# A change to a kernel

A Trainium2 kernel in Tile. Each change is traced through the code before it is run; then its result is given, and at the end why.

## The inputs

From the reference program:

~~~python
D_MODEL = 1024
BATCH = 1
SEQ = 4096
DEPTH = 1
CHUNK = 64
N_MIXERS = 2
N_POOL_LAYERS = (DEPTH + N_MIXERS - 1) // N_MIXERS
N_GLA_LAYERS = DEPTH // N_MIXERS
POOL_WIDTH = D_MODEL
POOL_WINDOWS = (2, 4, 8, 16)
POOL_GROUPS = len(POOL_WINDOWS)
POOL_GROUP_DIM = POOL_WIDTH // POOL_GROUPS
GLA_HEADS = 4
GLA_KEY_WIDTH = D_MODEL // 2
GLA_VALUE_WIDTH = D_MODEL
GLA_HEAD_K = GLA_KEY_WIDTH // GLA_HEADS
GLA_HEAD_V = GLA_VALUE_WIDTH // GLA_HEADS
GLA_GATE_RANK = 16
GLA_GATE_NORMALIZER = 16.0
GLA_IN_WIDTH = 2 * GLA_KEY_WIDTH + 2 * GLA_VALUE_WIDTH + GLA_GATE_RANK
RMS_EPS = 1e-6
kernel_name = "hybrid_pool_gla_streaming_trunk"
_drawn_inputs = setup_inputs
def setup_inputs(seed: int = 0) -> dict:
    key = jax.random.key(seed)
    ks = jax.random.split(key, 16)
    nrm = jax.random.normal
    f32 = jnp.float32
    NP, NG = N_POOL_LAYERS, N_GLA_LAYERS
    return {
        "x": nrm(ks[0], (BATCH, SEQ, D_MODEL), f32),
        "norm_w": 1.0 + 0.02 * nrm(ks[1], (DEPTH, D_MODEL), f32),
        "pool_in_w": nrm(ks[2], (NP, D_MODEL, 2 * POOL_WIDTH), f32) * D_MODEL ** -0.5,
        "pool_group_w": nrm(ks[3], (NP, POOL_GROUPS, POOL_GROUP_DIM, POOL_GROUP_DIM), f32) * POOL_GROUP_DIM ** -0.5,
        "pool_group_b": 0.02 * nrm(ks[4], (NP, POOL_GROUPS, POOL_GROUP_DIM), f32),
        "pool_scale": 1.0 + 0.1 * nrm(ks[5], (NP, POOL_WIDTH), f32),
        "pool_out_w": nrm(ks[6], (NP, POOL_WIDTH, D_MODEL), f32) * POOL_WIDTH ** -0.5,
        "gla_in_w": nrm(ks[7], (NG, D_MODEL, GLA_IN_WIDTH), f32) * D_MODEL ** -0.5,
        "gla_gk_w": nrm(ks[8], (NG, GLA_GATE_RANK, GLA_KEY_WIDTH), f32) * GLA_GATE_RANK ** -0.5,
        "gla_gk_b": 0.02 * nrm(ks[9], (NG, GLA_KEY_WIDTH), f32),
        "gla_head_norm_w": 1.0 + 0.02 * nrm(ks[10], (NG, GLA_HEAD_V), f32),
        "gla_out_w": nrm(ks[11], (NG, GLA_VALUE_WIDTH, D_MODEL), f32) * GLA_VALUE_WIDTH ** -0.5,
        "final_norm_w": 1.0 + 0.02 * nrm(ks[12], (D_MODEL,), f32),
    }
def setup_inputs(seed=0):
    import zlib
    import numpy as np
    out = dict(_drawn_inputs(seed))
    spreads = {}
    factors = {'norm_w': 3.958, 'pool_group_b': 5.392, 'final_norm_w': 2.888}
    for name, (base, spread) in spreads.items():
        noise = np.random.default_rng([zlib.crc32(name.encode()), seed]).standard_normal(out[name].shape)
        drawn = base * np.exp(spread * noise) if base else spread * noise
        out[name] = __import__('jax').numpy.asarray(drawn.astype(out[name].dtype))
    for name, factor in factors.items():
        out[name] = (out[name] * factor).astype(out[name].dtype)
    return out
~~~

## The kernel

This version passes the check below.

~~~python
from collections import deque
from contextlib import ExitStack
import numpy as np
import concourse.bass as bass
import concourse.tile as tile
from concourse import mybir
from concourse._compat import with_exitstack
F32 = mybir.dt.float32
F32R = mybir.dt.float32r
AF = mybir.ActivationFunctionType
ALU = mybir.AluOpType
P = 128
D = 1024
S = 4096
H = 512
TB = 1024
NB = S // TB
NK = D // P
TO = 512
NBO = S // TO
TH = TO // 2
HIST = 16
NS = 11
NV = 8
EPS = 1e-6
P1, P2, P3, P4, P5, P6, P7 = range(1, 8)
ORDER_IN = (P1, P2, P6, P7, P5, P4, P3)
ORDER_OUT = (P1, P7, P6, P2, P5, P4, P3)
class Slots:
    clock = 0
    def __init__(self, tiles):
        self.free = deque((0, t) for t in tiles)
        self.used = {}
    def age(self):
        return self.free[0][0] if self.free else float("inf")
    def take(self, view):
        _, t = self.free.popleft()
        ap = view(t)
        self.used[id(ap)] = (ap, t)
        return ap
    def give(self, ap):
        _, t = self.used.pop(id(ap))
        Slots.clock += 1
        self.free.append((Slots.clock, t))
@with_exitstack
def kernel_body(
    ctx: ExitStack,
    tc: tile.TileContext,
    x: bass.AP,
    xt: bass.AP,
    in_w: bass.AP,
    wut: bass.AP,
    group_w: bass.AP,
    cols: bass.AP,
    inv_count: bass.AP,
    eye: bass.AP,
    out_w: bass.AP,
    final_w: bass.AP,
    out: bass.AP,
):
    nc = tc.nc
    const = ctx.enter_context(tc.tile_pool(name="const", bufs=1))
    mem = ctx.enter_context(tc.tile_pool(name="mem", bufs=1))
    small = ctx.enter_context(tc.tile_pool(name="small", bufs=2))
    psum = ctx.enter_context(tc.tile_pool(name="psum", bufs=1, space=bass.MemoryType.PSUM))
    dram = ctx.enter_context(tc.tile_pool(name="dram", bufs=1, space=bass.MemoryType.DRAM))
    banks = [psum.tile([P, H], F32, tag=f"bank{i}", name=f"bank{i}") for i in range(8)]
    def new_w(i):
        return [
            mem.tile([P, 2, 2, H], F32R, tag=f"w{i}_{h}", name=f"w{i}_{h}") for h in range(2)
        ]
    w = {i: new_w(i) for i in (P1, P2, P6, P7)}
    ops = [mem.tile([P, 4 * H], F32R, tag=f"op{i}", name=f"op{i}") for i in range(4)]
    st = Slots([mem.tile([P, D], F32, tag=f"st{i}", name=f"st{i}") for i in range(NS)])
    vt = Slots(
        [mem.tile([P, 2 * (HIST + H)], F32, tag=f"vt{i}", name=f"vt{i}") for i in range(NV)]
    )
    def unused_w(*products):
        tiles = [
            mem.tile([P, 4 * H], F32, tag=f"w{i}_{h}", name=f"early{i}_{h}")
            for i in products for h in range(2)
        ]
        return Slots([t[:, j * D : (j + 1) * D] for t in tiles for j in range(2)])
    early, early5 = unused_w(P4, P3), unused_w(P5)
    keep = [3]
    def take(pattern="p (a b) -> p a b", pool=None, **sizes):
        sizes = sizes or {"a": 2}
        if pool is None:
            spare = len(vt.free) > keep[0] or not st.free
            pool = vt if spare and vt.age() < st.age() else st
        return pool.take(lambda t: t[:, 0:D].rearrange(pattern, **sizes))
    def take_v():
        return vt.take(lambda t: t.rearrange("p (a b) -> p a b", a=2))
    def give(ap):
        next(p for p in (st, vt, early, early5) if id(ap) in p.used).give(ap)
    def add(dst, a, b):
        nc.vector.tensor_tensor(out=dst, in0=a, in1=b, op=ALU.add)
    def sub(dst, a, b):
        nc.vector.tensor_tensor(out=dst, in0=a, in1=b, op=ALU.subtract)
    def mul(dst, a, b):
        nc.vector.tensor_tensor(out=dst, in0=a, in1=b, op=ALU.mult)
    def copy(dst, src, func=AF.Copy):
        nc.scalar.activation(dst, src, func)
    def split(dst, src):
        copy(dst[:, 0], src)
        sub(dst[:, 1], src, dst[:, 0].bitcast(F32))
    colt = const.tile([P, 24], F32, name="colt")
    norm_c = [colt[:, k : k + 1] for k in range(NK)]
    bias_c = [colt[:, 8 + k : 9 + k] for k in range(NK)]
    scale_c = [colt[:, 16 + k : 17 + k] for k in range(NK)]
    invt = const.tile([P, 4, HIST], F32, name="invt")
    tails = const.tile([P, 2, 2, HIST], F32, name="tails")
    wvd = [dram.tile([P, 2, H], F32, name=f"wvd{k}") for k in range(4)]
    wbd = {
        i: [dram.tile([P, 2, H], F32, name=f"wbd{i}_{h}") for h in range(2)]
        for i in range(P1, P7 + 1)
    }
    wod = {
        i: [dram.tile([P, 2, H], F32, name=f"wod{i}_{h}") for h in range(2)]
        for i in range(P1, P7 + 1)
    }
    sd = [
        {
            i: [dram.tile([P, 2, H], F32, name=f"sd{b}_{i}_{h}") for h in range(2)]
            for i in (P1, P2, P7, P4)
        }
        for b in range(NB)
    ]
    yd = [dram.tile([P, NK, TO], F32, name=f"yd{b}") for b in range(NBO)]
    rd = [[dram.tile([1, H], F32, name=f"rd{b}_{t}") for t in range(2)] for b in range(NB)]
    def rsqrt(dst, tmp, ms):
        nc.scalar.activation(tmp, ms, AF.Sqrt)
        nc.vector.reciprocal(out=dst, in_=tmp)
        mul(tmp, dst, ms)
        mul(tmp, tmp, dst)
        nc.vector.tensor_scalar(
            out=tmp, in0=tmp, scalar1=-0.5, scalar2=1.5, op0=ALU.mult, op1=ALU.add
        )
        mul(dst, dst, tmp)
    def load_rows(mat, k, c):
        u = take()
        nc.sync.dma_start(
            out=u, in_=mat[k * P : (k + 2) * P, c : c + H].rearrange("(t p) c -> p t c", p=P)
        )
        return u
    def copy_scaled(dst, u, c):
        nc.scalar.activation(dst[:, 0], u, AF.Copy, scale=c)
        nc.vector.scalar_tensor_tensor(
            out=dst[:, 1], in0=u, scalar=c, in1=dst[:, 0].bitcast(F32),
            op0=ALU.mult, op1=ALU.subtract,
        )
    def scale_rows(u, cs):
        for j in range(2):
            nc.scalar.activation(u[:, j], u[:, j], AF.Copy, scale=cs[j])
    def split_scaled(dst, u, cs):
        for j in range(2):
            copy_scaled(dst[:, :, j], u[:, j], cs[j])
    def combine(b11, b21, b12, b22):
        sub(b12, b22, b12)
        add(b11, b12, b11)
        sub(b21, b21, b11)
        t1 = take()
        sub(t1, b22, b11)
        return {P6: b11, P7: b12, P5: t1, P4: b21, P3: b22}
    def pair(cs, h, kh):
        k = 4 * kh + 2 * h
        return cs[k : k + 2]
    def store_weights(dst, h, b11, b21, b12, b22):
        nc.sync.dma_start(out=dst[P1][h], in_=b11)
        nc.sync.dma_start(out=dst[P2][h], in_=b21)
        for i, u in combine(b11, b21, b12, b22).items():
            nc.sync.dma_start(out=dst[i][h], in_=u)
            give(u)
    def make_wb(h):
        g0 = load_rows(in_w, 2 * h, D + H)
        g1 = load_rows(in_w, 4 + 2 * h, D + H)
        v0, v1 = take(), take()
        nc.sync.dma_start(out=v0, in_=wvd[h])
        nc.sync.dma_start(out=v1, in_=wvd[2 + h])
        scale_rows(g0, pair(norm_c, h, 0))
        scale_rows(g1, pair(norm_c, h, 1))
        store_weights(wbd, h, g0, g1, v0, v1)
    def make_wo(h):
        us = {}
        for n in range(2):
            for kh in range(2):
                us[kh, n] = load_rows(out_w, 4 * kh + 2 * h, n * H)
                scale_rows(us[kh, n], pair(scale_c, h, kh))
        store_weights(wod, h, us[0, 0], us[1, 0], us[0, 1], us[1, 1])
    def load_w(src, i):
        for h in range(2):
            u = take()
            nc.sync.dma_start(out=u, in_=src[i][h])
            split(w[i][h], u)
            give(u)
    def load_group_w(q):
        g = take("p (t c) -> p t c", early, t=4)
        for j in range(2):
            c = slice(2 * j, 2 * j + 2)
            nc.sync.dma_start(
                out=g[:, c, :], in_=group_w[2 * q + j].rearrange("(t p) c -> p t c", p=P)
            )
        return g
    def load_wut(q, k, pool):
        r = take("p (k t c) -> p k t c", pool, k=2, t=4)
        nc.sync.dma_start(out=r, in_=wut[q, k : k + 2].rearrange("k p t c -> p k t c"))
        return r
    def fold(q, k, g, r, ps2, o):
        for kk in range(2):
            for j in range(2):
                for t in range(2):
                    mm = nc.tensor.matmul(
                        ps2[kk][:, j * 256 : (j + 1) * 256],
                        r[:, kk, 2 * j + t, :],
                        g[:, 2 * j + t, :],
                        start=(t == 0),
                        stop=(t == 1),
                    )
            with tc.high_priority():
                nc.scalar.activation(o[:, kk], ps2[kk], AF.Copy, scale=norm_c[k + kk])
        give(r)
        return mm
    sums, held = {}, {}
    def load_row(b, half, j, pool=None):
        row = b * TB + (1 - half) * H
        rows = x[row : row + H, :].rearrange("(p j) d -> p j d", j=4)
        u = take("p (a b) -> p a b", pool, a=1)
        nc.sync.dma_start(out=u[:, 0], in_=rows[:, j, :])
        held[b, half, j] = u
    def square_row(b, half, j):
        if j == 0:
            sums[b, half] = small.tile([P, 4], F32, tag="ss", name=f"ss{b}_{half}")
        u = held.pop((b, half, j))
        nc.scalar.activation(
            u[:, 0], u[:, 0], AF.Square, accum_out=sums[b, half][:, j : j + 1]
        )
        give(u)
    def stats(b, half):
        ms = small.tile([P, 4], F32, tag="ms", name=f"ms{b}_{half}")
        nc.vector.tensor_scalar(
            out=ms, in0=sums[b, half], scalar1=1.0 / D, scalar2=EPS, op0=ALU.mult, op1=ALU.add
        )
        tmp = small.tile([P, 4], F32, tag="tmp", name=f"tmp{b}_{half}")
        rs = small.tile([P, 4], F32, tag="rs", name=f"rs{b}_{half}")
        rsqrt(rs, tmp, ms)
        return rs
    def store_rs(b, half, rs):
        nc.sync.dma_start(out=rd[b][half][0].rearrange("(p j) -> p j", j=4), in_=rs)
    def spread_rs(half, rs, after):
        hl = small.tile([P, 2, 4], F32R, tag="hl", name=f"hl{half}")
        split(hl, rs)
        r = w[P7][0]
        for s in range(2):
            nc.vector.tensor_tensor(
                out=r[:, s, 0].rearrange("p (a j) -> p a j", j=4),
                in0=ident.rearrange("p a b -> p (a b)")[:, 0:P].unsqueeze(2).to_broadcast([P, P, 4]),
                in1=hl[:, s].bitcast(F32).unsqueeze(1).to_broadcast([P, P, 4]),
                op=ALU.mult,
            )
        with tc.issue_after(after):
            for s in range(2):
                nc.tensor.matmul(
                    banks[7], ones, r[:, s, 0], start=s == 0, stop=s == 1, skip_group_check=True
                )
        if half == 0:
            rstd[0] = take()
        copy(rstd[0][:, half], banks[7])
    rstd = {}
    def load_rstd(b, half):
        if half == 0:
            rstd[b] = take()
        nc.sync.dma_start(out=rstd[b][:, half], in_=rd[b][half][0].partition_broadcast(P))
    def normalize(b, half, u):
        mul(u, u, rstd[b][:, half].unsqueeze(1).to_broadcast([P, 2, H]))
    xs = [{} for _ in range(NB)]
    turn = [0]
    def next_op(pattern, **sizes):
        t = ops[turn[0] % 4]
        turn[0] += 1
        return t.rearrange(pattern, **sizes)
    def split_halves(us, saved=None):
        ts = []
        for h, u in enumerate(us):
            t = next_op("p (s a b) -> p s a b", s=2, a=2)
            split(t, u)
            if saved is not None:
                nc.scalar.dma_start(out=saved[h], in_=u)
            ts.append(t)
        return ts
    def load_x(b, half, kh):
        us = []
        for h in range(2):
            u = take()
            k = 4 * kh + 2 * h
            nc.sync.dma_start(out=u, in_=xt[2 * b + 1 - half, :, k : k + 2, :])
            us.append(u)
        return us
    def load_saved(b, i):
        us = []
        for h in range(2):
            u = take()
            nc.sync.dma_start(out=u, in_=sd[b][i][h])
            us.append(u)
        return us
    def load_in(q, b, i):
        s = xs[b]
        if i == P1:
            s["11"] = load_saved(b, P1) if q else load_x(b, 0, 0)
        elif i == P2:
            s["12"] = load_saved(b, P2) if q else load_x(b, 0, 1)
        elif i == P6:
            s["21"] = load_saved(b, P7) if q else load_x(b, 1, 0)
            s["22"] = load_saved(b, P4) if q else load_x(b, 1, 1)
    def form_in(q, b, i):
        s = xs[b]
        if i in (P1, P2):
            if q == 0 and b > 0:
                for u in s["11" if i == P1 else "12"]:
                    normalize(b, 0, u)
        elif i == P6:
            s["2"] = [take(pool=early if q == 0 and b == 0 else None) for _ in range(2)]
            for h in range(2):
                if q == 0:
                    sub(s["21"][h], s["11"][h], s["21"][h])
                sub(s["2"][h], s["22"][h], s["21"][h])
        elif i == P5:
            for h in range(2):
                add(s["11"][h], s["2"][h], s["11"][h])
            for u in s.pop("2"):
                give(u)
    def normalize_a2(b):
        for h in range(2):
            normalize(b, 1, xs[b]["21"][h])
            normalize(b, 1, xs[b]["22"][h])
        if b > 0:
            give(rstd.pop(b))
    def split_in(q, b, i):
        s = xs[b]
        key = {P1: "11", P2: "12", P6: "2", P7: "21", P5: "11", P4: "22", P3: "12"}[i]
        raw = q == 0 and b == 0
        unsaved = q == 1 or raw and i in (P1, P2)
        t = split_halves(s[key], None if unsaved else sd[b].get(i))
        if i == P6 and not raw:
            form_s4(b)
        if i not in (P1, P2, P6):
            for u in s.pop(key):
                give(u)
        return t
    def form_s4(b):
        for u, s2 in zip(xs[b]["12"], xs[b]["2"]):
            sub(u, u, s2)
    last_mm = [None]
    def mm3(ps, lt, r, start, stop):
        for n, (a, b) in enumerate(((lt[0], r[0]), (lt[0], r[1]), (lt[1], r[0]))):
            last_mm[0] = nc.tensor.matmul(
                ps, a, b, start=start and n == 0, stop=stop and n == 2, skip_group_check=True
            )
    bank_of = {P1: "x", P2: "x", P6: "y", P5: "y", P3: "y", P7: "v", P4: "v"}
    def product_in(i, t, sets, by_bank):
        ps = sets[bank_of[i]]
        halves = [(h, ct) for h in range(2) for ct in range(4)]
        if by_bank:
            halves = [(h, ct) for ct in range(4) for h in range(2)]
        for h, ct in halves:
            c = slice(ct * P, (ct + 1) * P)
            for kk in range(2):
                mm3(
                    ps[ct],
                    (w[i][h][:, 0, kk, c], w[i][h][:, 1, kk, c]),
                    (t[h][:, 0, kk], t[h][:, 1, kk]),
                    i in (P1, P7) and h == 0 and kk == 0,
                    h == 1 and kk == 1,
                )
    def product_out(i, t, sets):
        ps = sets[bank_of[i]]
        for j in range(2):
            c = slice(j * P, (j + 1) * P)
            for k in range(4):
                wk = w[i][k // 2]
                mm3(
                    ps[j],
                    (t[:, 0, k, c], t[:, 1, k, c]),
                    (wk[:, 0, k % 2], wk[:, 1, k % 2]),
                    i in (P1, P7) and k == 0,
                    k == 3,
                )
    def pool(b, q, half, vs, sgs):
        first = b == 0 and half == 1
        last = b == NB - 1 and half == 0
        end = HIST + H
        for g in range(2):
            grp = 2 * q + g
            win = 2 << grp
            v, sg = vs[g], sgs[g]
            if first:
                nc.vector.memset(v[:, :, 0:HIST], 0.0)
                if win == 2:
                    copy(v[:, :, HIST - 1 : HIST], v[:, :, HIST : HIST + 1])
            else:
                copy(v[:, :, 0:HIST], tails[:, g])
            if not last:
                copy(tails[:, g], v[:, :, H:])
            s = take_v()
            at = HIST
            if win == 2:
                sub(s[:, :, at:], v[:, :, at - 1 : end - 1], v[:, :, at:])
            else:
                lo = HIST - (win - 2)
                add(s[:, :, lo:], v[:, :, lo:end], v[:, :, lo - 1 : end - 1])
                n = 2
                while n < win:
                    lo = HIST - (win - 2 * n)
                    size = end - lo
                    a = at - HIST + lo
                    add(s[:, :, a - n : a - n + size], s[:, :, a : a + size],
                        s[:, :, a - n : a - n + size])
                    at -= n
                    n *= 2
                if first:
                    mul(
                        s[:, :, at : at + HIST], s[:, :, at : at + HIST],
                        invt[:, grp].unsqueeze(1).to_broadcast([P, 2, HIST]),
                    )
                nc.vector.scalar_tensor_tensor(
                    out=s[:, :, at : at + H], in0=s[:, :, at : at + H], scalar=1.0 / win,
                    in1=v[:, :, HIST:], op0=ALU.mult, op1=ALU.subtract,
                )
            for j in range(2):
                nc.vector.scalar_tensor_tensor(
                    out=sg[:, j], in0=s[:, j, at : at + H], scalar=bias_c[2 * grp + j],
                    in1=sg[:, j], op0=ALU.add, op1=ALU.mult,
                )
            nc.sync.dma_start(
                out=yd[2 * b + 1 - half][:, 2 * grp : 2 * grp + 2, :], in_=sg
            )
            give(v)
            give(s)
            give(sg)
    ev = {}
    def cells(us, lo=0):
        return [us[c // 2][:, c % 2, lo:] for c in range(4)]
    def evict_in(b, q, i, sets):
        ps = sets[bank_of[i]]
        raw = q == 0 and b == 0
        if i == P1:
            if raw:
                ev["21"] = [take() for _ in range(2)]
                for c, u in enumerate(cells(ev["21"])):
                    copy(u, ps[c])
            else:
                for c in range(4):
                    copy(sets["y"][c], ps[c])
        elif i == P2:
            ev["11"] = [take() for _ in range(2)]
            for c, u in enumerate(cells(ev["11"])):
                if raw:
                    mul(u, ps[c], rstd[b][:, 0])
                else:
                    copy(u, ps[c], AF.Silu)
            if raw:
                for u in ev["11"]:
                    copy(u, u, AF.Silu)
        elif i == P6:
            if not raw:
                ev["21"] = [take() for _ in range(2)]
            for c, u in enumerate(cells(ev["21"])):
                copy(u, ps[c])
        elif i == P7:
            ev["22"] = [take_v() for _ in range(2)]
            for c, u in enumerate(cells(ev["22"], HIST)):
                copy(u, ps[c])
        elif i == P5:
            for c, u in enumerate(cells(ev["22"], HIST)):
                add(u, ps[c], u)
        elif i == P4:
            for c, u in enumerate(cells(ev["21"])):
                add(u, ps[c], u)
            for u in ev["21"]:
                copy(u, u, AF.Silu)
        else:
            ev["12"] = [take_v() for _ in range(2)]
            for c, u in enumerate(cells(ev["12"], HIST)):
                copy(u, ps[c])
    oxs = [{} for _ in range(NBO)]
    hs = [{} for _ in range(NBO)]
    def load_y(b, half, kh):
        u = take("p (a b) -> p a b", a=4)
        t = (1 - half) * TH
        nc.sync.dma_start(out=u, in_=yd[b][:, 4 * kh : 4 * kh + 4, t : t + TH])
        return u
    def load_h(b, half):
        for j in range(2):
            u = take("p (a b) -> p a b", a=2)
            r = b * TO + (1 - half) * TH + j * P
            nc.sync.dma_start(out=u.rearrange("p a b -> p (a b)"), in_=x[r : r + P, :])
            hs[b][half, j] = u
    def load_o(b, i):
        s = oxs[b]
        if i == P1:
            s["11"] = load_y(b, 0, 0)
        elif i == P7:
            s["21"] = load_y(b, 1, 0)
        elif i == P6:
            s["22"] = load_y(b, 1, 1)
        elif i == P2:
            s["12"] = load_y(b, 0, 1)
            load_h(b, 1)
        elif i == P5:
            load_h(b, 0)
    def split_o(b, i):
        s = oxs[b]
        t = next_op("p (s a b) -> p s a b", s=2, a=4)
        if i == P7:
            s["3"] = take("p (a b) -> p a b", a=4)
            sub(s["3"], s["11"], s["21"])
        elif i == P6:
            add(s["21"], s["21"], s["22"])
            sub(s["11"], s["21"], s["11"])
        elif i == P3:
            sub(s["12"], s["12"], s["11"])
            give(s.pop("11"))
        key = {P1: "11", P7: "3", P6: "11", P2: "12", P5: "21", P4: "22", P3: "12"}[i]
        split(t, s[key])
        if i not in (P1, P6, P2):
            give(s.pop(key))
        return t
    fw = []
    def mean_square(b, half, ss, tag=""):
        n = ss.shape[1]
        ms = small.tile([P, n], F32, tag="ms", name=f"oms{b}_{half}{tag}")
        nc.vector.tensor_scalar(
            out=ms, in0=ss, scalar1=1.0 / D, scalar2=EPS, op0=ALU.mult, op1=ALU.add
        )
        return ms
    def inverse(b, half, ms, tag=""):
        n = ms.shape[1]
        tmp = small.tile([P, n], F32, tag="tmp", name=f"otmp{b}_{half}{tag}")
        rs = small.tile([P, n], F32, tag="rs", name=f"ors{b}_{half}{tag}")
        rsqrt(rs, tmp, ms)
        return rs
    def row_of(b, half, j):
        r = b * TO + (1 - half) * TH + j * P
        return slice(r, r + P)
    def finish(b, half):
        ss = small.tile([P, 2], F32, tag="ss", name=f"oss{b}_{half}")
        us = [hs[b].pop((half, j)) for j in range(2)]
        for j in range(2):
            junk = take("p (a b) -> p a b", a=2)
            nc.scalar.activation(junk, us[j], AF.Square, accum_out=ss[:, j : j + 1])
            give(junk)
        rs = inverse(b, half, mean_square(b, half, ss))
        for j in range(2):
            nc.vector.scalar_tensor_tensor(
                out=us[j], in0=us[j], scalar=rs[:, j : j + 1], in1=fw[0],
                op0=ALU.mult, op1=ALU.mult,
            )
            nc.sync.dma_start(
                out=out[row_of(b, half, j), :], in_=us[j].rearrange("p a b -> p (a b)")
            )
            give(us[j])
    left = {}
    def start_last(b):
        ss = small.tile([P, 2], F32, tag="ss", name=f"lss{b}")
        junk = take()
        for j in range(2):
            u = hs[b][0, j][:, 0]
            nc.scalar.activation(junk[:, j], u, AF.Square, accum_out=ss[:, j : j + 1])
            mul(u, u, fw[0][:, 0])
        left["ms"] = mean_square(b, 0, ss, "l")
        left["junk"] = junk
    def finish_last(b, j):
        u, ms, junk = hs[b].pop((0, j)), left["ms"], left["junk"]
        ss = small.tile([P, 1], F32, tag="ss", name=f"rss{b}_{j}")
        nc.scalar.activation(junk[:, j], u[:, 1], AF.Square, accum_out=ss)
        nc.vector.tensor_scalar(
            out=ss, in0=ss, scalar1=1.0 / D, scalar2=ms[:, j : j + 1], op0=ALU.mult, op1=ALU.add
        )
        rs = inverse(b, 0, ss, f"r{j}")
        rows = row_of(b, 0, j)
        nc.scalar.activation(u[:, 0], u[:, 0], AF.Copy, scale=rs)
        nc.sync.dma_start(out=out[rows, :H], in_=u[:, 0])
        nc.vector.scalar_tensor_tensor(
            out=u[:, 1], in0=u[:, 1], scalar=rs, in1=fw[0][:, 1], op0=ALU.mult, op1=ALU.mult
        )
        nc.sync.dma_start(out=out[rows, H:], in_=u[:, 1])
    def evict_o(b, i, sets):
        ps = sets[bank_of[i]]
        final = b == NBO - 1
        for j in range(2):
            if i == P1:
                copy(sets["y"][j], ps[j])
                continue
            half, n = {P7: (1, 1), P6: (1, 0), P2: (0, 0), P5: (1, 1), P4: (1, 0), P3: (0, 1)}[i]
            u = hs[b][half, j][:, n]
            add(u, ps[j], u)
            if i == P3 and final:
                finish_last(b, j)
        if i == P2 and final:
            start_last(b)
        if i == P4:
            finish(b, 1)
        elif i == P3 and not final:
            finish(b, 0)
    steps = [("a", b, i) for b in range(NB) for i in ORDER_IN]
    steps += [("b", b, i) for b in range(NB) for i in ORDER_IN]
    steps += [("o", b, i) for b in range(NBO) for i in ORDER_OUT]
    split_up = {}
    def step(n):
        return steps[n] if n < len(steps) else (None, 0, 0)
    def load(n):
        kind, b, i = step(n)
        if kind == "o":
            load_o(b, i)
        elif kind:
            load_in(kind == "b", b, i)
    def form(n):
        kind, b, i = step(n)
        if kind in ("a", "b"):
            form_in(kind == "b", b, i)
    def split_step(n):
        kind, b, i = step(n)
        if kind == "o":
            split_up[n] = split_o(b, i)
        elif kind:
            split_up[n] = split_in(kind == "b", b, i)
    def sets_of(kind, b):
        if kind == "o":
            r = 3 * b
            p = [banks[2 * ((r + j) % 4) : 2 * ((r + j) % 4) + 2] for j in range(3)]
            return {"x": p[0], "v": p[1], "y": p[2]}
        return {"x": banks[0:4], "v": banks[0:4], "y": banks[4:8]}
    def run(n):
        kind, b, i = steps[n]
        sets = sets_of(kind, b)
        if kind == "o":
            product_out(i, split_up.pop(n), sets)
            evict_o(b, i, sets)
        else:
            product_in(i, split_up.pop(n), sets, i == P1)
            if n == 1:
                return
            evict_in(b, 0 if kind == "a" else 1, i, sets)
    pending = []
    def pool_later(n):
        kind, b, i = steps[n]
        if i == P4:
            args = (b, 0 if kind == "a" else 1, 1, ev.pop("22"), ev.pop("21"))
            wait = 0 if kind == "a" else 1 if b < NB - 1 else 2
        elif i == P3:
            args = (b, 0 if kind == "a" else 1, 0, ev.pop("12"), ev.pop("11"))
            wait = 1 if kind == "a" else 2 if b < NB - 1 else 5
        else:
            return
        pending.append((n + wait, args))
    def pool_due(n):
        while pending and pending[0][0] <= n:
            pool(*pending.pop(0)[1])
    warm = ops[3][:, 0:H]
    nc.vector.memset(warm.bitcast(F32), 0.0)
    for c in range(12):
        nc.tensor.matmul(
            banks[4 + c % 4], warm[:, 0:P], warm, start=True, stop=True, skip_group_check=True
        )
    nc.scalar.dma_start(out=colt, in_=cols)
    xs[0]["11"] = [take() for _ in range(2)]
    g0 = [take() for _ in range(2)]
    first = [next_op("p (s a b) -> p s a b", s=2, a=2) for _ in range(2)]
    for k in range(4):
        h, kk = divmod(k, 2)
        with tc.high_priority():
            nc.sync.dma_start(out=xs[0]["11"][h][:, kk], in_=xt[1, :, k, :])
            nc.scalar.dma_start(out=g0[h][:, kk], in_=in_w[k * P : (k + 1) * P, D : D + H])
    for k in range(4):
        h, kk = divmod(k, 2)
        split(first[h][:, :, kk], xs[0]["11"][h][:, kk])
        copy_scaled(w[P1][h][:, :, kk], g0[h][:, kk], norm_c[k])
        for ct in range(4):
            c = slice(ct * P, (ct + 1) * P)
            wk = w[P1][h]
            mm3(
                banks[ct], (wk[:, 0, kk, c], wk[:, 1, kk, c]),
                (first[h][:, 0, kk], first[h][:, 1, kk]), k == 0, k == 3,
            )
    load(1)
    g1 = [load_rows(in_w, 4 + 2 * h, D) for h in range(2)]
    ident = take(pool=early)
    nc.sync.dma_start(out=ident.rearrange("p a b -> p (a b)")[:, 0:P], in_=eye)
    ones = w[P7][1][:, 0, 0, 0:P]
    nc.vector.memset(ones.bitcast(F32), 1.0)
    with tc.high_priority():
        evict_in(0, 0, P1, sets_of("a", 0))
    split_step(1)
    for h in range(2):
        split_scaled(w[P2][h], g1[h], pair(norm_c, h, 1))
    for j in range(4):
        load_row(0, 0, j)
    chunks = [(h, 2 * h, 4 + 2 * h) for h in range(2)]
    gw = load_group_w(0)
    ru = {(0, 0): [load_wut(0, k, early5) for k in chunks[0][1:]]}
    for j in range(4):
        square_row(0, 0, j)
    rs = stats(0, 0)
    for j in range(4):
        load_row(0, 1, j)
    ru[0, 1] = [load_wut(0, k, early5) for k in chunks[1][1:]]
    run(1)
    spread_rs(0, rs, last_mm[0].ins)
    for j in range(4):
        square_row(0, 1, j)
    rs = stats(0, 1)
    load(2)
    gw1 = load_group_w(1)
    for h in range(2):
        scale_rows(g0[h], pair(norm_c, h, 0))
    evict_in(0, 0, P2, sets_of("a", 0))
    for u in cells(ev["21"]):
        mul(u, u, rstd[0][:, 0])
    for u in xs[0]["11"]:
        normalize(0, 0, u)
    v0, v1 = [None] * 2, [None] * 2
    for h, ka, kb in chunks:
        v0[h], v1[h] = take(pool=early), take()
        mm = fold(0, ka, gw, ru[0, h][0], banks[4:6], v0[h])
        if h == 1:
            spread_rs(1, rs, mm.ins)
            give(ident)
            normalize_a2(0)
        fold(0, kb, gw, ru[0, h][1], banks[6:8], v1[h])
        sub(v0[h], v1[h], v0[h])
        add(g0[h], v0[h], g0[h])
        split(w[P6][h], g0[h])
    give(gw)
    gw = gw1
    form(2)
    for h, *ks in chunks:
        for m, k in enumerate(ks):
            r = load_wut(1, k, early if h == 0 else early5)
            o = take(pool=early5)
            fold(1, k, gw, r, banks[4 + 2 * m : 6 + 2 * m], o)
            nc.sync.dma_start(out=wvd[2 * m + h], in_=o)
            give(o)
    give(gw)
    prime = w[P1][0]
    for c in range(4):
        nc.tensor.matmul(
            banks[4 + c], prime[:, 0, 0, 0:P], prime[:, 0, 0], start=True, stop=True,
            skip_group_check=True,
        )
        copy(banks[4 + c], cells(ev["21"])[c])
    split_step(2)
    for h in range(2):
        split(w[P7][h], v0[h])
        give(v0[h])
    nc.sync.dma_start(out=invt, in_=inv_count)
    nc.scalar.activation(colt[:, 8:10], colt[:, 8:10], AF.Copy, scale=2.0)
    nc.scalar.activation(colt[:, 16:18], colt[:, 16:18], AF.Copy, scale=0.5)
    def rest_of_first(n):
        i = ORDER_IN[n]
        if i == P6:
            for h in range(2):
                normalize(0, 0, xs[0]["12"][h])
                nc.sync.dma_start(out=sd[0][P1][h], in_=xs[0]["11"][h])
                nc.sync.dma_start(out=sd[0][P2][h], in_=xs[0]["12"][h])
            give(rstd.pop(0))
            form_s4(0)
            w[P5] = new_w(P5)
            for h in range(2):
                scale_rows(g1[h], pair(norm_c, h, 1))
                t1 = take(pool=early)
                sub(t1, v1[h], g0[h])
                sub(g1[h], g1[h], g0[h])
                split(w[P5][h], t1)
                give(t1)
                give(g0[h])
        elif i == P7:
            w[P4] = new_w(P4)
            for h in range(2):
                split(w[P4][h], g1[h])
                give(g1[h])
        elif i == P5:
            w[P3] = new_w(P3)
            for h in range(2):
                split(w[P3][h], v1[h])
                give(v1[h])
    at = {"load": 2, "split": 2}
    def advance(what, n, f, reach):
        while at[what] + 1 < len(steps) and at[what] + 1 <= n + reach(*steps[at[what] + 1]):
            at[what] += 1
            f(at[what])
    def load_reach(kind, b, i):
        return 3 if kind == "a" and i == P6 else 4 if kind == "o" else 3
    def split_reach(kind, b, i):
        return 2 if kind == "o" and (b, i) != (0, P1) else 1
    def row_plan(b):
        if b == 0:
            return (
                {P6: range(4), P7: (4, 5), P5: (6, 7)},
                {P7: range(4), P5: (4, 5), P4: (6, 7)},
            )
        return (
            {P1: (0, 1), P2: (2, 3), P6: (4, 5), P7: (6, 7)},
            {P6: (0, 1), P7: (2, 3), P5: (4, 5), P4: (6, 7)},
        )
    scales = {}
    for n in range(2, len(steps)):
        kind, b, i = steps[n]
        ahead = kind == "a" and b + 1 < NB
        keep[0] = 5 if kind == "b" and b == NB - 1 else 3
        advance("load", n, load, load_reach)
        if ahead:
            rows, squares = row_plan(b)
            for half, rs in scales.items():
                store_rs(b + 1, half, rs)
                load_rstd(b + 1, half)
            scales.clear()
            for j in squares.get(i, ()):
                square_row(b + 1, j // 4, j % 4)
                if j % 4 == 3:
                    scales[j // 4] = stats(b + 1, j // 4)
            for j in rows.get(i, ()):
                load_row(b + 1, j // 4, j % 4, early if b == 0 and i == P6 else None)
        if kind == "a" and b == 0:
            rest_of_first(n)
        if kind == "a" and b > 0 and i == P1:
            normalize_a2(b)
        form(n + 2)
        advance("split", n, split_step, split_reach)
        pool_due(n)
        run(n)
        if kind in ("a", "b"):
            pool_later(n)
            if kind == "a":
                pool_due(n)
            if b == NB - 1:
                load_w(wbd if kind == "a" else wod, i)
            if i == P5:
                if kind == "a" and b in (1, 2):
                    make_wb(b - 1)
                elif kind == "b" and b in (1, 2):
                    make_wo(b - 1)
            if kind == "b" and b == NB - 1 and i == P3:
                f = take("p (a b) -> p a b", a=2)
                nc.sync.dma_start(
                    out=f.rearrange("p a b -> p (a b)"), in_=final_w.partition_broadcast(P)
                )
                fw.append(f)
def kernel(**inputs):
    import concourse.bacc as bacc
    from concourse.bass_utils import run_bass_kernel_spmd
    x = np.ascontiguousarray(inputs["x"][0])
    in_w = inputs["pool_in_w"][0]
    group_w = np.ascontiguousarray(inputs["pool_group_w"][0])
    def by_part(v):
        return np.ascontiguousarray(v).reshape(NK, P).T
    wut = in_w[:, :D].T.reshape(2, 4, P, NK, P).transpose(0, 3, 2, 1, 4)
    cols = np.concatenate(
        [
            by_part(inputs["norm_w"][0]),
            by_part(inputs["pool_group_b"][0].reshape(-1)),
            by_part(inputs["pool_scale"][0]),
        ],
        axis=1,
    )
    inv = np.array(
        [[(2 << g) / min(t + 1, 2 << g) for t in range(HIST)] for g in range(4)], np.float32
    )
    given = {
        "x": x,
        "xt": x.reshape(S // H, H, NK, P).transpose(0, 3, 2, 1),
        "in_w": in_w,
        "wut": wut,
        "group_w": group_w,
        "cols": cols,
        "inv_count": np.broadcast_to(inv, (P, 4, HIST)),
        "eye": np.eye(P, dtype=np.float32),
        "out_w": inputs["pool_out_w"][0],
        "final_w": inputs["final_norm_w"],
    }
    nc = bacc.Bacc(
        "TRN2", target_bir_lowering=False, num_devices=1, dynamic_dma_scratch_size=1024
    )
    arrays, args = {}, []
    for name, a in given.items():
        a = np.ascontiguousarray(a)
        arrays[f"in_{name}"] = a
        args.append(
            nc.dram_tensor(f"in_{name}", a.shape, mybir.dt.from_np(a.dtype), kind="ExternalInput").ap()
        )
    args.append(nc.dram_tensor("out_0", (S, D), F32, kind="ExternalOutput").ap())
    with tile.TileContext(nc) as tc:
        kernel_body(tc, *args)
    r = run_bass_kernel_spmd(nc, [arrays], core_ids=[0])
    return r.results[0]["out_0"].reshape(1, S, D)
~~~

## The check

Each version is built for the chip and then run in the instruction-level simulator with its race detector on. The run must end, and the outputs must be finite and agree with the reference within bounds. A version can fail by a data race, a semaphore race, a deadlock, NaN or inf, wrong values, a read of memory that it has not written, or a refusal by the build. The simulator fills memory that was never written with NaN and refuses most reads of bytes that still belong to an earlier tile. Tile gives a tile its slot at its first write; tiles of one tag take their slots in the order in which the code first writes them, while other ready work may be reordered; a deadlock over slots is found when the kernel is built.

## Change 1, to the kernel above

~~~diff
--- before.py
+++ after.py
@@ -81,7 +81,7 @@
             for i in products for h in range(2)
         ]
         return Slots([t[:, j * D : (j + 1) * D] for t in tiles for j in range(2)])
-    early, early5 = unused_w(P4, P3), unused_w(P5)
+    early = unused_w(P4, P3, P5)
     keep = [3]
     def take(pattern="p (a b) -> p a b", pool=None, **sizes):
         sizes = sizes or {"a": 2}
@@ -92,7 +92,7 @@
     def take_v():
         return vt.take(lambda t: t.rearrange("p (a b) -> p a b", a=2))
     def give(ap):
-        next(p for p in (st, vt, early, early5) if id(ap) in p.used).give(ap)
+        next(p for p in (st, vt, early) if id(ap) in p.used).give(ap)
     def add(dst, a, b):
         nc.vector.tensor_tensor(out=dst, in0=a, in1=b, op=ALU.add)
     def sub(dst, a, b):
@@ -201,25 +201,27 @@
                 out=g[:, c, :], in_=group_w[2 * q + j].rearrange("(t p) c -> p t c", p=P)
             )
         return g
-    def load_wut(q, k, pool):
-        r = take("p (k t c) -> p k t c", pool, k=2, t=4)
-        nc.sync.dma_start(out=r, in_=wut[q, k : k + 2].rearrange("k p t c -> p k t c"))
+    def load_wut(q, k, by=2):
+        r = take("p (k t c) -> p k t c", early, k=2, t=4)
+        for kk in range(0, 2, by):
+            nc.sync.dma_start(
+                out=r[:, kk : kk + by],
+                in_=wut[q, k + kk : k + kk + by].rearrange("k p t c -> p k t c"),
+            )
         return r
     def fold(q, k, g, r, ps2, o):
         for kk in range(2):
             for j in range(2):
                 for t in range(2):
-                    mm = nc.tensor.matmul(
+                    nc.tensor.matmul(
                         ps2[kk][:, j * 256 : (j + 1) * 256],
                         r[:, kk, 2 * j + t, :],
                         g[:, 2 * j + t, :],
                         start=(t == 0),
                         stop=(t == 1),
                     )
-            with tc.high_priority():
-                nc.scalar.activation(o[:, kk], ps2[kk], AF.Copy, scale=norm_c[k + kk])
+            nc.scalar.activation(o[:, kk], ps2[kk], AF.Copy, scale=norm_c[k + kk])
         give(r)
-        return mm
     sums, held = {}, {}
     def load_row(b, half, j, pool=None):
         row = b * TB + (1 - half) * H
@@ -246,7 +248,7 @@
         return rs
     def store_rs(b, half, rs):
         nc.sync.dma_start(out=rd[b][half][0].rearrange("(p j) -> p j", j=4), in_=rs)
-    def spread_rs(half, rs, after):
+    def spread_rs(half, rs):
         hl = small.tile([P, 2, 4], F32R, tag="hl", name=f"hl{half}")
         split(hl, rs)
         r = w[P7][0]
@@ -257,11 +259,10 @@
                 in1=hl[:, s].bitcast(F32).unsqueeze(1).to_broadcast([P, P, 4]),
                 op=ALU.mult,
             )
-        with tc.issue_after(after):
-            for s in range(2):
-                nc.tensor.matmul(
-                    banks[7], ones, r[:, s, 0], start=s == 0, stop=s == 1, skip_group_check=True
-                )
+        for s in range(2):
+            nc.tensor.matmul(
+                banks[7], ones, r[:, s, 0], start=s == 0, stop=s == 1, skip_group_check=True
+            )
         if half == 0:
             rstd[0] = take()
         copy(rstd[0][:, half], banks[7])
@@ -314,7 +315,7 @@
     def form_in(q, b, i):
         s = xs[b]
         if i in (P1, P2):
-            if q == 0 and b > 0:
+            if q == 0:
                 for u in s["11" if i == P1 else "12"]:
                     normalize(b, 0, u)
         elif i == P6:
@@ -332,15 +333,12 @@
         for h in range(2):
             normalize(b, 1, xs[b]["21"][h])
             normalize(b, 1, xs[b]["22"][h])
-        if b > 0:
-            give(rstd.pop(b))
+        give(rstd.pop(b))
     def split_in(q, b, i):
         s = xs[b]
         key = {P1: "11", P2: "12", P6: "2", P7: "21", P5: "11", P4: "22", P3: "12"}[i]
-        raw = q == 0 and b == 0
-        unsaved = q == 1 or raw and i in (P1, P2)
-        t = split_halves(s[key], None if unsaved else sd[b].get(i))
-        if i == P6 and not raw:
+        t = split_halves(s[key], None if q else sd[b].get(i))
+        if i == P6:
             form_s4(b)
         if i not in (P1, P2, P6):
             for u in s.pop(key):
@@ -349,19 +347,20 @@
     def form_s4(b):
         for u, s2 in zip(xs[b]["12"], xs[b]["2"]):
             sub(u, u, s2)
-    last_mm = [None]
     def mm3(ps, lt, r, start, stop):
         for n, (a, b) in enumerate(((lt[0], r[0]), (lt[0], r[1]), (lt[1], r[0]))):
-            last_mm[0] = nc.tensor.matmul(
+            nc.tensor.matmul(
                 ps, a, b, start=start and n == 0, stop=stop and n == 2, skip_group_check=True
             )
     bank_of = {P1: "x", P2: "x", P6: "y", P5: "y", P3: "y", P7: "v", P4: "v"}
-    def product_in(i, t, sets, by_bank):
+    def product_in(i, t, sets, by_bank, between=None):
         ps = sets[bank_of[i]]
         halves = [(h, ct) for h in range(2) for ct in range(4)]
         if by_bank:
             halves = [(h, ct) for ct in range(4) for h in range(2)]
-        for h, ct in halves:
+        for n, (h, ct) in enumerate(halves):
+            if n == 4 and between:
+                between()
             c = slice(ct * P, (ct + 1) * P)
             for kk in range(2):
                 mm3(
@@ -441,28 +440,15 @@
         return [us[c // 2][:, c % 2, lo:] for c in range(4)]
     def evict_in(b, q, i, sets):
         ps = sets[bank_of[i]]
-        raw = q == 0 and b == 0
         if i == P1:
-            if raw:
-                ev["21"] = [take() for _ in range(2)]
-                for c, u in enumerate(cells(ev["21"])):
-                    copy(u, ps[c])
-            else:
-                for c in range(4):
-                    copy(sets["y"][c], ps[c])
+            for c in range(4):
+                copy(sets["y"][c], ps[c])
         elif i == P2:
             ev["11"] = [take() for _ in range(2)]
             for c, u in enumerate(cells(ev["11"])):
-                if raw:
-                    mul(u, ps[c], rstd[b][:, 0])
-                else:
-                    copy(u, ps[c], AF.Silu)
-            if raw:
-                for u in ev["11"]:
-                    copy(u, u, AF.Silu)
+                copy(u, ps[c], AF.Silu)
         elif i == P6:
-            if not raw:
-                ev["21"] = [take() for _ in range(2)]
+            ev["21"] = [take() for _ in range(2)]
             for c, u in enumerate(cells(ev["21"])):
                 copy(u, ps[c])
         elif i == P7:
@@ -629,16 +615,14 @@
             p = [banks[2 * ((r + j) % 4) : 2 * ((r + j) % 4) + 2] for j in range(3)]
             return {"x": p[0], "v": p[1], "y": p[2]}
         return {"x": banks[0:4], "v": banks[0:4], "y": banks[4:8]}
-    def run(n):
+    def run(n, between=None):
         kind, b, i = steps[n]
         sets = sets_of(kind, b)
         if kind == "o":
             product_out(i, split_up.pop(n), sets)
             evict_o(b, i, sets)
         else:
-            product_in(i, split_up.pop(n), sets, i == P1)
-            if n == 1:
-                return
+            product_in(i, split_up.pop(n), sets, i == P1, between)
             evict_in(b, 0 if kind == "a" else 1, i, sets)
     pending = []
     def pool_later(n):
@@ -657,96 +641,85 @@
             pool(*pending.pop(0)[1])
     warm = ops[3][:, 0:H]
     nc.vector.memset(warm.bitcast(F32), 0.0)
-    for c in range(12):
+    for c in range(14):
         nc.tensor.matmul(
             banks[4 + c % 4], warm[:, 0:P], warm, start=True, stop=True, skip_group_check=True
         )
     nc.scalar.dma_start(out=colt, in_=cols)
-    xs[0]["11"] = [take() for _ in range(2)]
-    g0 = [take() for _ in range(2)]
-    first = [next_op("p (s a b) -> p s a b", s=2, a=2) for _ in range(2)]
-    for k in range(4):
-        h, kk = divmod(k, 2)
-        with tc.high_priority():
-            nc.sync.dma_start(out=xs[0]["11"][h][:, kk], in_=xt[1, :, k, :])
-            nc.scalar.dma_start(out=g0[h][:, kk], in_=in_w[k * P : (k + 1) * P, D : D + H])
-    for k in range(4):
-        h, kk = divmod(k, 2)
-        split(first[h][:, :, kk], xs[0]["11"][h][:, kk])
-        copy_scaled(w[P1][h][:, :, kk], g0[h][:, kk], norm_c[k])
-        for ct in range(4):
-            c = slice(ct * P, (ct + 1) * P)
-            wk = w[P1][h]
-            mm3(
-                banks[ct], (wk[:, 0, kk, c], wk[:, 1, kk, c]),
-                (first[h][:, 0, kk], first[h][:, 1, kk]), k == 0, k == 3,
-            )
+    ones = w[P7][1][:, 0, 0, 0:P]
+    nc.vector.memset(ones.bitcast(F32), 1.0)
+    chunks = [(h, k) for h in range(2) for k in (2 * h, 4 + 2 * h)]
+    gw, ru, g0 = [None] * 2, {}, []
+    gw[0] = load_group_w(0)
+    ru[0, 0] = load_wut(0, 0, by=1)
+    ru[0, 4] = load_wut(0, 4)
+    g0.append(load_rows(in_w, 0, D))
+    ru[0, 2] = load_wut(0, 2)
+    g0.append(load_rows(in_w, 2, D))
+    load_row(0, 0, 0)
+    load_row(0, 0, 1)
+    ru[0, 6] = load_wut(0, 6)
+    load_row(0, 0, 2)
+    load_row(0, 0, 3)
+    ident = take(pool=early)
+    nc.sync.dma_start(out=ident.rearrange("p a b -> p (a b)")[:, 0:P], in_=eye)
+    gw[1] = load_group_w(1)
+    ru[1, 0] = load_wut(1, 0)
+    load(0)
+    v0, v1 = [None] * 2, [None] * 2
+    for n, (h, k) in enumerate(chunks):
+        if k < 4:
+            o = v0[h] = take()
+        else:
+            o = v1[h] = take(pool=early)
+        fold(0, k, gw[0], ru[0, k], banks[2 * (n % 2) : 2 * (n % 2) + 2], o)
+        if n == 1:
+            for hh in range(2):
+                split_scaled(w[P1][hh], g0[hh], pair(norm_c, hh, 0))
+        elif n == 2:
+            for j in range(4):
+                square_row(0, 0, j)
+            rs = stats(0, 0)
+    give(gw[0])
+    for h, k in chunks[1:]:
+        ru[1, k] = load_wut(1, k)
+    for j in range(4):
+        load_row(0, 1, j, early if j < 2 else None)
     load(1)
     g1 = [load_rows(in_w, 4 + 2 * h, D) for h in range(2)]
-    ident = take(pool=early)
-    nc.sync.dma_start(out=ident.rearrange("p a b -> p (a b)")[:, 0:P], in_=eye)
-    ones = w[P7][1][:, 0, 0, 0:P]
-    nc.vector.memset(ones.bitcast(F32), 1.0)
-    with tc.high_priority():
-        evict_in(0, 0, P1, sets_of("a", 0))
+    def second_side(h):
+        sub(v0[h], v1[h], v0[h])
+        for j, c in enumerate(pair(norm_c, h, 0)):
+            nc.vector.scalar_tensor_tensor(
+                out=g0[h][:, j], in0=g0[h][:, j], scalar=c, in1=v0[h][:, j],
+                op0=ALU.mult, op1=ALU.add,
+            )
+        split(w[P6][h], g0[h])
+    for n, (h, k) in enumerate(chunks):
+        o = take(pool=early)
+        fold(1, k, gw[1], ru[1, k], banks[2 * (n % 2) : 2 * (n % 2) + 2], o)
+        nc.sync.dma_start(out=wvd[k // 2], in_=o)
+        give(o)
+        if n == 0:
+            spread_rs(0, rs)
+            form(0)
+            split_step(0)
+            second_side(0)
+    give(gw[1])
+    load(2)
+    for j in range(4):
+        square_row(0, 1, j)
+    rs = stats(0, 1)
+    run(0, lambda: spread_rs(1, rs))
+    give(ident)
+    form(1)
     split_step(1)
     for h in range(2):
         split_scaled(w[P2][h], g1[h], pair(norm_c, h, 1))
-    for j in range(4):
-        load_row(0, 0, j)
-    chunks = [(h, 2 * h, 4 + 2 * h) for h in range(2)]
-    gw = load_group_w(0)
-    ru = {(0, 0): [load_wut(0, k, early5) for k in chunks[0][1:]]}
-    for j in range(4):
-        square_row(0, 0, j)
-    rs = stats(0, 0)
-    for j in range(4):
-        load_row(0, 1, j)
-    ru[0, 1] = [load_wut(0, k, early5) for k in chunks[1][1:]]
+    second_side(1)
+    normalize_a2(0)
+    form(2)
     run(1)
-    spread_rs(0, rs, last_mm[0].ins)
-    for j in range(4):
-        square_row(0, 1, j)
-    rs = stats(0, 1)
-    load(2)
-    gw1 = load_group_w(1)
-    for h in range(2):
-        scale_rows(g0[h], pair(norm_c, h, 0))
-    evict_in(0, 0, P2, sets_of("a", 0))
-    for u in cells(ev["21"]):
-        mul(u, u, rstd[0][:, 0])
-    for u in xs[0]["11"]:
-        normalize(0, 0, u)
-    v0, v1 = [None] * 2, [None] * 2
-    for h, ka, kb in chunks:
-        v0[h], v1[h] = take(pool=early), take()
-        mm = fold(0, ka, gw, ru[0, h][0], banks[4:6], v0[h])
-        if h == 1:
-            spread_rs(1, rs, mm.ins)
-            give(ident)
-            normalize_a2(0)
-        fold(0, kb, gw, ru[0, h][1], banks[6:8], v1[h])
-        sub(v0[h], v1[h], v0[h])
-        add(g0[h], v0[h], g0[h])
-        split(w[P6][h], g0[h])
-    give(gw)
-    gw = gw1
-    form(2)
-    for h, *ks in chunks:
-        for m, k in enumerate(ks):
-            r = load_wut(1, k, early if h == 0 else early5)
-            o = take(pool=early5)
-            fold(1, k, gw, r, banks[4 + 2 * m : 6 + 2 * m], o)
-            nc.sync.dma_start(out=wvd[2 * m + h], in_=o)
-            give(o)
-    give(gw)
-    prime = w[P1][0]
-    for c in range(4):
-        nc.tensor.matmul(
-            banks[4 + c], prime[:, 0, 0, 0:P], prime[:, 0, 0], start=True, stop=True,
-            skip_group_check=True,
-        )
-        copy(banks[4 + c], cells(ev["21"])[c])
     split_step(2)
     for h in range(2):
         split(w[P7][h], v0[h])
@@ -757,20 +730,17 @@
     def rest_of_first(n):
         i = ORDER_IN[n]
         if i == P6:
-            for h in range(2):
-                normalize(0, 0, xs[0]["12"][h])
-                nc.sync.dma_start(out=sd[0][P1][h], in_=xs[0]["11"][h])
-                nc.sync.dma_start(out=sd[0][P2][h], in_=xs[0]["12"][h])
-            give(rstd.pop(0))
-            form_s4(0)
             w[P5] = new_w(P5)
             for h in range(2):
-                scale_rows(g1[h], pair(norm_c, h, 1))
                 t1 = take(pool=early)
                 sub(t1, v1[h], g0[h])
-                sub(g1[h], g1[h], g0[h])
                 split(w[P5][h], t1)
                 give(t1)
+                for j, c in enumerate(pair(norm_c, h, 1)):
+                    nc.vector.scalar_tensor_tensor(
+                        out=g1[h][:, j], in0=g1[h][:, j], scalar=c, in1=g0[h][:, j],
+                        op0=ALU.mult, op1=ALU.subtract,
+                    )
                 give(g0[h])
         elif i == P7:
             w[P4] = new_w(P4)
@@ -806,6 +776,7 @@
         kind, b, i = steps[n]
         ahead = kind == "a" and b + 1 < NB
         keep[0] = 5 if kind == "b" and b == NB - 1 else 3
+        print(n,steps[n],'st',len(st.free),'vt',len(vt.free),'early',len(early.free),flush=True)
         advance("load", n, load, load_reach)
         if ahead:
             rows, squares = row_plan(b)
~~~

### Trace

**Step 1. Hunks in order.**
- `early = unused_w(P4, P3, P5)`: the two pools become one. Its tiles carry tags `w4_0, w4_1, w3_0, w3_1, w5_0, w5_1`, each bufs=1. `give` loses `early5`.
- `load_wut` always takes from `early`, with an optional split into two DMAs. `fold` loses the priority and its return value.
- `spread_rs` loses `issue_after`; it still touches `banks[7]`, `w[P7][0]` and `ident`.
- `form_in`, `normalize_a2`, `split_in` and `evict_in` lose the block-0 special cases. `mm3` loses `last_mm`. `product_in` and `run` gain `between`.
- The prologue is rewritten: 14 warm matmuls, folds on banks 0..3, `v1[h] = take(pool=early)`, `second_side`, `run(0, ...)`.
- `rest_of_first` at P6 drops block-0 work and fuses the g1 scaling. A `print` is added.

**Step 2. Layout of `early`.** `unused_w` loops over products, then h; the Slots list takes two slices per tile. Twelve entries result: E0,E1 in `w4_0`; E2,E3 in `w4_1`; E4,E5 in `w3_0`; E6,E7 in `w3_1`; E8,E9 in `w5_0`; E10,E11 in `w5_1`. `take` pops from the left and `give` appends on the right. The later weights `new_w(P5)`, `new_w(P4)` and `new_w(P3)` use the same tags, so the first write of each waits until every access to the early tile of its tag has ended.

**Step 3. Prologue takes.** Does the longest-lived value fall in a tile that must be freed before that value is read? In code order: `gw[0]`=E0, `ru[0,0]`=E1, `ru[0,4]`=E2, `ru[0,2]`=E3, `ru[0,6]`=E4, `ident`=E5, `gw[1]`=E6, `ru[1,0]`=E7. Then the first fold loop:
- n=0 (h 0, k 0): `v0[0]` comes from st; `give(r)` returns E1.
- n=1 (h 0, k 4): `o = v1[h] = take(pool=early)` with queue E8,E9,E10,E11,E1, so `v1[0]`=E8; E2 returns.
- n=2: `v0[1]` from st; E3 returns.
- n=3: `v1[1]`=E9; E4 returns.

Both `v1` values sit in the early tile of tag `w5_0`. They are given back only in `rest_of_first` at P5, after `split(w[P3][h], v1[h])`.

**Step 4. Queue onward to P6.** `give(gw[0])` leaves E10,E11,E1,E2,E3,E4,E0. `ru[1,4]`=E10, `ru[1,2]`=E11, `ru[1,6]`=E1; rows j=0,1 take E2,E3. Left: E4,E0.

Second fold loop:
- n=0: o=E4, gives E7 then E4; queue E0,E7,E4.
- n=1: o=E0, gives E10,E0; queue E7,E4,E10,E0.
- n=2: o=E7, gives E11,E7; queue E4,E10,E0,E11,E7.
- n=3: o=E4, gives E1,E4; queue E10,E0,E11,E7,E1,E4.

`give(gw[1])` adds E6, the squared rows add E2,E3, and `give(ident)` adds E5. `form(2)` takes `s["2"]` from E10 and E0. At n=2 of the main loop, `load_row(..., early if b == 0 and i == P6 else None)` runs four times and takes E11,E7,E1,E4. Left: E6,E2,E3,E5.

**Step 5. `rest_of_first` at P6.** For h=0, `t1 = take(pool=early)` is E6, in the early tile of tag `w3_1`. Then `split(w[P5][h], t1)` starts with `copy(dst[:, 0], src)`, the first write of the new `w5_0`. That write needs the old `w5_0` tile released, hence the last reads of E8 and E9.

The last reader of E9 is `split(w[P3][1], v1[1])`. Its first instruction is the first write of the new `w3_1`, which needs the old `w3_1` tile released. That tile holds E6, and E6 is read by `split(w[P5][0], t1)`.

Could reordering escape this? Moving the P3 split ahead of the P5 split is not possible, since it needs the slot that t1 occupies; the reverse order needs the slot that `v1[1]` occupies. The two splits each need the other to finish. The cycle is made of slot releases and does not depend on engine order.

**Step 6. Was the cycle closed before the change?** `v1[h]` was then `take()` from st or vt, and `early5` kept E8..E11 apart from the t1 take. The folds, their outputs and `give(o)` on `early5` all ended before P5's first write. Both protections are removed in this version.

**Step 7. Does the tracing stop earlier by running out of slots?** An empty deque would raise during the build.
- st has 11 entries and vt 8, 19 in all.
- Live before the n=2 square: g0 2, rows 4, load(0) 2, v0 2, which is 10; the square returns 4.
- Then rows 2, load(1) 2, g1 2, rstd 1 and load(2) 4 bring 17.
- `take` allows vt below `keep` when st is empty, so 17 of 19 fits.
- The last two rows return (15), rstd returns (14), `ev["11"]` takes 2 (16), and v0 returns (14).

By the age rule vt gives up 5, then 1 more when st is empty; one row comes back, leaving 3 free. At P7, `rest_of_first` returns g1 (both in vt) before `ev["22"]` takes 2, so `take_v` has entries. Early never empties: its low points are 2 and then 4 entries. No exhaustion appears in this stretch.

**Step 8. PSUM and `between`.** Does the spread collide with the product? `run(0, ...)` puts P1 in banks 0..3, and `between` fires at n==4, using `banks[7]`. The copies `copy(sets["y"][c], ps[c])` follow in code and write banks 4..7, with the bank-7 write after the copy out of `banks[7]`; Tile's dependency tracking on the bank orders them. The lambda reads the current `rs`, which `stats(0, 1)` has set. Closed.

**Step 9. Operands and names.** `second_side` uses `scalar_tensor_tensor` on SBUF fp32 with a [P,1] scalar, legal for the Vector engine. `g1·c − g0` at P6 matches the former scaling followed by subtraction, and t1 uses the updated g0. `ones` is memset before either spread, and `ident` is loaded before the first. The `print` touches `early`, `st` and `vt`, which exist.

**Step 10. Weighing.** The arithmetic and bank use hold up. The slot cycle between `w5_0` (holding `v1[1]`) and `w3_1` (holding the first t1) is present on every schedule and is met when slots are assigned at build time, before any simulated read. The forecast is a deadlock over slots; the remaining doubt is an error in the hand-run FIFO.

Verdict before the run: it deadlocks (chance of passing: 4 in 100).

### Result

The version deadlocked.

~~~text
DeadlockException: Deadlock detected!
Tile w3_1_710 (needed by I-713, InstActivation from kernel.py::103) is waiting for a slot of tag 'w3_1' (without tag= or offset=, a tile's tag is its name) of pool 'mem' (bufs=1); all of that tag's slots are held by early3_1_111.
Tile w5_0_549 (needed by I-552, InstActivation from kernel.py::103) is waiting for a slot of tag 'w5_0' (without tag= or offset=, a tile's tag is its name) of pool 'mem' (bufs=1); all of that tag's slots are held by early5_0_112.
If the tiles on a line above must be live at the same time, raise bufs= for their tag or give some of them another tag.
  line 861, in kernel: with tile.TileContext(nc) as tc:
~~~

## Trying a fix

Step 5 found this fault: `w5_0_549` waits on `early5_0_112`, which holds `v1`, and `w3_1_710` waits on `early3_1_111`, which holds the first `t1`. The repair must keep `v1` outside `early`; exchanging its pool with the shorter-lived `v0` costs no prologue slot.

~~~diff
--- before.py
+++ after.py
@@ -670,7 +670,7 @@
     for n, (h, k) in enumerate(chunks):
         if k < 4:
-            o = v0[h] = take()
+            o = v0[h] = take(pool=early)
         else:
-            o = v1[h] = take(pool=early)
+            o = v1[h] = take()
         fold(0, k, gw[0], ru[0, k], banks[2 * (n % 2) : 2 * (n % 2) + 2], o)
         if n == 1:
~~~

The other takes from `early` stay as traced, with `v0` in E8 and E9, and `split(w[P7][h], v0[h])` reads them without needing any later weight slot. The cycle is gone. `v1` keeps two main entries until P5: at n=2 `st` is empty and `vt` has three free, but returns of `g0`, `g1` and the inputs precede the next takes. Readers of E10 and E11 must run ahead of the write of `w5_1`; the message lists no wait there. A hidden fault remains possible. Chance of passing: 85 in 100.

The patched version passed the check.

The run confirms that exchanging the pools of `v0` and `v1` removes the cycle; the patched version was not run on a chip. The patch cures the fault for the check, keeps the merged pool and adds no explicit ordering; the first write of the new `w5_0` now waits for the readers of `v0` instead of those of `v1`. It gives up two main entries from the return of `v0` until P5. "must keep `v1` outside `early`" is too strong: to break the reported cycle it is enough that `v1[1]` leave `early5_0`, or that the first `t1` leave `early3_1`, the other place to mend. The try is also inexact on `g1`: it is returned at P7, after `ev["21"]` is taken at P6. Only the returns of `g0` and of the inputs in `xs[0]["21"]` come before that take.

## Why change 1 failed

The deciding rule is that a tag with `bufs=1` has one slot, given at the first write and held until the old tile's last accesses end. It comes from the code, what the check states about slots, and the message.

Before the change, `v1[h]` came from `take()` in the main pools, and `early5` held only fold inputs and outputs that were finished with before P5's first write. No reader of `early5_0` then had to write a later weight tag that waited for `t1`.

On a chip. The build stops while the instructions are being ordered, so no program exists and nothing reaches a chip.

The trace in hindsight. The forecast of the deadlock was right. Step 5 decided it, resting on the slot walk of steps 3 and 4.

Step 7 is false in "Early never empties: its low points are 2 and then 4 entries". The queue does not empty in this stretch, but with E4,E0 left the second loop's first `o = take(pool=early)` leaves one entry before `fold` returns E7. At P6 the first `t1` leaves three. The conclusion of no exhaustion stands.

The result settles the doubt about the hand-run FIFO for the two tags named. The patched version passed, so no second fault appeared behind the first. Its run also bears out the outcome of steps 8 and 9 for the check: the bank order, operands and values, whose lines the patch left unchanged, were accepted.

To carry over. When values are placed in scratch tiles laid over single-slot weight tags, list for each new weight's first write which values still live in the old tile of its tag, and check that no reader of them must itself wait, directly or through further slots, for that first write.
